# A change to a kernel

A Trainium2 kernel in raw Bass. Each change is traced through the code before it is run; then its result is given, and at the end why.

## The inputs

From the reference program:

~~~python
D_MODEL = 1024
BATCH = 1
SEQ = 256
DEPTH = 2
FOX_HEADS = 8
FOX_HEAD_DIM = 64
FOX_W = FOX_HEADS * FOX_HEAD_DIM
FORGET_BIAS_MEAN = 3.0
FORGET_W_SCALE = 0.1
RET_HEADS = 8
RET_QK_DIM = 64
RET_V_DIM = 128
RET_QK_W = RET_HEADS * RET_QK_DIM
RET_V_W = RET_HEADS * RET_V_DIM
RET_CHUNK = 128
MLA_HEADS = 8
MLA_Q_RANK = 384
MLA_KV_RANK = 256
MLA_NOPE_DIM = 64
MLA_ROPE_DIM = 32
MLA_V_DIM = 64
MLA_QK_DIM = MLA_NOPE_DIM + MLA_ROPE_DIM
MLA_V_W = MLA_HEADS * MLA_V_DIM
N_BRANCHES = 3
Q_BLOCK = 128
ROPE_THETA = 10000.0
RMS_EPS = 1e-6
D_FF = 3584
N_EXPERTS = 8
TOP_K = 2
N_DENSE = (DEPTH + 1) // 2
N_MOE = DEPTH // 2
IN_SPLITS = (FOX_W, FOX_W, FOX_W, FOX_HEADS,
             RET_QK_W, RET_QK_W, RET_V_W, RET_V_W,
             MLA_Q_RANK, MLA_KV_RANK, MLA_ROPE_DIM,
             N_BRANCHES * D_MODEL)
D_IN = 3 * FOX_W + FOX_HEADS + 2 * RET_QK_W + 2 * RET_V_W + MLA_Q_RANK + MLA_KV_RANK + MLA_ROPE_DIM + N_BRANCHES * D_MODEL
~~~

The reference program's inputs, by name, type and shape:

~~~text
x: float32 [1, 256, 1024]
norm_mix_w: float32 [2, 1024]
w_in: float32 [2, 1024, 8360]
fox_f_bias: float32 [2, 8]
ret_gn_w: float32 [2, 1024]
mla_q_norm_w: float32 [2, 384]
mla_kv_norm_w: float32 [2, 256]
mla_w_uq: float32 [2, 384, 768]
mla_w_uk: float32 [2, 256, 512]
mla_w_uv: float32 [2, 256, 512]
w_br_fox: float32 [2, 512, 1024]
w_br_ret: float32 [2, 1024, 1024]
w_br_mla: float32 [2, 512, 1024]
w_out: float32 [2, 1024, 1024]
norm_ffn_w: float32 [2, 1024]
dense_w_gate: float32 [1, 1024, 3584]
dense_w_up: float32 [1, 1024, 3584]
dense_w_down: float32 [1, 3584, 1024]
moe_w_router: float32 [1, 1024, 8]
moe_w_gate: float32 [1, 8, 1024, 3584]
moe_w_up: float32 [1, 8, 1024, 3584]
moe_w_down: float32 [1, 8, 3584, 1024]
final_norm_w: float32 [1024]
~~~

## The kernel

This version passes the check below. Parts that the changes do not touch are left out, as marked.

~~~python
from contextlib import ExitStack
import numpy as np
import concourse.bass as bass
from concourse import mybir
F32 = mybir.dt.float32
F32R = mybir.dt.float32r
BF16 = mybir.dt.bfloat16
I32 = mybir.dt.int32
ALU = mybir.AluOpType
ACT = mybir.ActivationFunctionType
AX = mybir.AxisListType
P = 128
D = 1024
SEQ = 256
DEPTH = 2
HEADS = 8
FOX_D = 64
RET_K, RET_V = 64, 128
# ... lines 19 to 23 left out
EPS = 1e-6
THETA = 10000.0
NB = SEQ // P
KC = D // P
MASKED = -1e30
CUM_PARTS = 3
CUM_ROWS = 32 * CUM_PARTS
WIDTHS = dict(fq=512, fk=512, fv=512, ff=8, rq=512, rk=512, rv=1024, rg=1024,
              cq=Q_RANK, ckv=KV_RANK, kr=ROPE, gl=3 * D)
START = {}
_at = 0
for _name, _w in WIDTHS.items():
    START[_name] = _at
    _at += _w
D_IN = _at
CONST_PARTS = dict(ident=P, causal=2 * P, cum=2 * P, decay=HEADS * 2 * P, ret_cos=NB * RET_K,
                   ret_sin=NB * RET_K, mla_cos=NB * ROPE, mla_sin=NB * ROPE, iota=P,
                   before=N_EXPERTS * N_EXPERTS)
CONST_AT = {}
_at = 0
for _name, _w in CONST_PARTS.items():
    CONST_AT[_name] = _at
    _at += _w
N_CONST = _at
FIRST_CONST = CONST_AT["decay"]
N_PARAM = DEPTH * KC + DEPTH * (Q_RANK + KV_RANK) // P
PARAM_AT = dict(gn=0, qn=DEPTH * KC, kvn=DEPTH * KC + DEPTH * Q_RANK // P)
def shape_constants():
    c = np.zeros((P, N_CONST), np.float32)
    def put(name, a):
        c[:, CONST_AT[name]:CONST_AT[name] + CONST_PARTS[name]] = a.reshape(P, -1)
    i = np.arange(P)
    put("ident", np.eye(P, dtype=np.float32))
    put("causal", np.concatenate([np.zeros((P, P)), np.where(i[None] <= i[:, None], 0.0, MASKED)], 1))
    put("cum", (i[:, None] <= np.arange(2 * P)[None]).astype(np.float32))
    gamma = 1.0 - 2.0 ** (-5.0 - np.arange(HEADS, dtype=np.float64))
    gap = np.arange(2 * P)[None] - i[:, None]
    decay = np.where(gap[:, None] >= 0, np.exp(np.maximum(gap, 0)[:, None] * np.log(gamma)[None, :, None]), 0.0)
    put("decay", decay * RET_K ** -0.5)
    for name, d in (("ret", RET_K), ("mla", ROPE)):
        inv = np.float32(THETA) ** (-np.arange(0, d, 2, dtype=np.float32) / np.float32(d))
        ang = (np.arange(SEQ, dtype=np.float32)[:, None] * inv.astype(np.float32)[None]).astype(np.float32)
        cos, sin = np.cos(ang), np.sin(ang)
        put(name + "_cos", np.concatenate([cos, cos], 1).reshape(NB, P, d).transpose(1, 0, 2))
        put(name + "_sin", np.concatenate([-sin, sin], 1).reshape(NB, P, d).transpose(1, 0, 2))
    put("iota", np.broadcast_to(i[None], (P, P)))
    e = np.arange(N_EXPERTS)
    put("before", np.broadcast_to((e[None, :] < e[:, None]).astype(np.float32), (P, N_EXPERTS, N_EXPERTS)))
    return c
GCOLS = 2048
MIX_RING = 4
DENSE_RING = 6
EXPERT_RING = 7
PAIR_RING = 3
AHEAD = 2
FT = 512
N_FT = D_FF // FT
DENSE_STEP = 6
N_DENSE_TURNS = D_FF // 256 // 2
EXPERT_G = 6 * N_FT
def mixer_plan():
    steps = []
    def project(tile, n, sides=()):
        sides = list(sides)
        for j in range(n):
            steps.append(("granule", tile, j, j == n - 1))
            if sides:
                for s in sides.pop(0):
                    steps.append(("side",) + s)
    def side(what, k=0):
        steps.append(("side", what, k))
    def turn(tile):
        steps.append(("turn", tile))
    side("norm_mix")
    project("fq", 2)
    project("ff", 1)
    project("cq", 2)
    project("ckvkr", 2)
    side("forget")
    project("fk", 2)
# ... lines 104 to 143 stand in the diff
    steps.append(("granule", "ret1", 1, True))
    steps.append(("granule", "out0", 0, False))
    turn("mergedT1")
    steps.append(("granule", "out1", 0, False))
    steps.append(("granule", "out0", 1, True))
    steps.append(("granule", "out1", 1, True))
    side("norm_ffn")
    return steps
PLAN = mixer_plan()
TAKEN_BY_ACT_ALONE = ("rg0", "rg1", "gate")
TAKEN_BY_DVE_ALONE = ("fox", "ret", "mla")
TAKEN_BY_THE_NORM = ("out",)
def takers(tile):
    if tile.startswith(TAKEN_BY_ACT_ALONE):
        return 1, 0
    if tile[:-1] in TAKEN_BY_THE_NORM:
        return 0, 0
    if tile[:-1] in TAKEN_BY_DVE_ALONE:
        return 0, 1
    return 1, 1
class Tiles:
    def __init__(self):
        self.bank, self.before, self.act, self.dve = {}, {}, {}, {}
        last, alternate, a, d = {}, 0, 0, 0
        for layer in range(DEPTH):
            for step in PLAN:
                if step[0] == "side":
                    continue
                key = layer, step[1]
                if step[0] == "turn" or step[2] == 0:
                    if step[1] in ("mergedT0", "mergedT1"):
                        self.bank[key], self.before[key] = 4 + 2 * int(step[1][-1]), None
                    else:
                        bank = 2 * (alternate % 2)
                        alternate += 1
                        self.bank[key], self.before[key] = bank, last.get(bank)
                        last[bank] = key
                if step[0] == "turn" or step[3]:
                    by_act, by_dve = takers(step[1])
                    a, d = a + by_act, d + by_dve
                    self.act[key], self.dve[key] = a, d
TILES = Tiles()
def numbered(keys_of):
    number = {}
    for layer in range(DEPTH):
        for step in PLAN:
            for key in keys_of(step):
                number[(layer,) + key] = len(number)
    return number
def scores_in(step):
    if step[0] == "side" and (step[1], step[2] < (16 if step[1] == "softmax" else HEADS)) in (
            ("softmax", True), ("retention", True)):
        yield step[1:]
def right_in(step):
    if step[1] == "cumulate":
        yield "cumulate", 0
    elif step[1] == "softmax" and 1 <= step[2] < 17 or step[1] == "retention" and step[2]:
        yield step[1], step[2] - 1
USE_OF_6 = numbered(scores_in)
USE_OF_7 = numbered(right_in)
TURNS = numbered(lambda step: [step[1:]] if step[0] == "turn" else [])
WIDE_SPLITS = numbered(lambda step: [step[1:]] if step[0] == "turn" and step[1][:-1] in (
    "oretT", "mergedT") else [])
def use_of_6(layer, what, k):
    return USE_OF_6[layer, what, k]
def use_of_7(layer, what, k):
    return USE_OF_7[layer, what, k]
def turn_count(layer, tile):
    return TURNS[layer, tile] + 1
def gate_slot(tile):
    branch, half = int(tile[4]), int(tile[5])
    return (branch + 3 * half) % 5
N_PARTS = 4
MISC_USES = N_PARTS + 1 + N_FT
MISC_ACT = 1 + N_FT
MISC_DVE = N_PARTS + N_FT
def misc_taken(u, E, half):
    a = max(u - N_PARTS + 1, 0)
    d = u + 1 if u < N_PARTS else u
    return E * MISC_ACT + (1 + a), E * MISC_DVE + (1 + max(d, 0) + N_PARTS * half)
# ... lines 224 to 231 left out
        self.slot, self.loads, self.before = [], [], []
# ... lines 233 to 240 left out
            else:
                s = (g - G_MOE) % EXPERT_RING
            loads[s] += 1
            self.slot.append(s)
            self.loads.append(loads[s])
            self.before.append(last[s])
            last[s] = g
STREAM = Stream()
def expert_order():
    order = []
    for i in range(N_FT + 1):
        if i < N_FT:
            order += [("gate", i, 0), ("gate", i, 1), ("up", i, 0), ("up", i, 1)]
        if i > 0:
            order += [("down", i - 1, 0), ("down", i - 1, 1)]
    return order
EXPERT_ORDER = expert_order()
def build(nc, x, norm_mix_w, w_in, fox_f_bias, ret_gn_w, mla_q_norm_w, mla_kv_norm_w, mla_w_uq,
          mla_w_uk, mla_w_uv, w_br_fox, w_br_ret, w_br_mla, w_out, norm_ffn_w, dense_w_gate,
          dense_w_up, dense_w_down, moe_w_router, moe_w_gate, moe_w_up, moe_w_down, final_norm_w,
          consts, out):
    ctx = ExitStack()
    def sb(name, shape, dtype=F32):
        return ctx.enter_context(nc.sbuf_tensor(name, shape, dtype))
    def sem(name):
        return ctx.enter_context(nc.semaphore(name))
    with ctx:
        x_sb = sb("x_sb", [P, NB, D])
        cst = sb("cst", [P, N_CONST])
        param_T = sb("param_T", [P, N_PARAM])
        hT_hi = sb("hT_hi", [P, KC, SEQ], F32R)
        hT_lo = sb("hT_lo", [P, KC, SEQ], F32R)
        raw_low = sb("raw_low", [P, MIX_RING, GCOLS])
        w_hi = sb("w_hi", [P, PAIR_RING, GCOLS], F32R)
        w_lo = sb("w_lo", [P, PAIR_RING, GCOLS], F32R)
        pick_head = sb("pick_head", [CUM_ROWS, HEADS], BF16)
        forget_bias = sb("forget_bias", [P, DEPTH, HEADS])
        router_raw = sb("router_raw", [P, KC, N_EXPERTS])
        router_w = sb("router_w", [P, KC, 2, N_EXPERTS], F32R)
        cum_01 = sb("cum_01", [P, 2 * P], F32R)
        stat = sb("stat", [P, 64])
        eps_col = sb("eps_col", [P, 1])
        zeros = sb("zeros", [P, P], F32R)
        table_loaded = sb("table_loaded", [P, 1])
        ARENA = 83 * 1024
        arena = sb("arena", [P, ARENA // 4])
        base = nc.sbuf_base - ARENA
        used = {}
        def at(region, offset, name, shape, dtype=F32):
            size = 4 * int(np.prod(shape[1:]))
            used[region] = max(used.get(region, 0), offset + size)
            start = dict(A=0, B=16384, C=28672, D=40960, R=57344, E=65536, X=0)[region]
            assert start + offset + size <= ARENA, (name, start + offset + size)
            return nc.alloc_sbuf_tensor_at(name, shape, dtype, offset=base + start + offset)
        K = 1024
        cq = at("A", 0, "cq", [P, NB, Q_RANK])
        ckvkr = at("A", 3 * K, "ckvkr", [P, NB, KV_RANK + ROPE])
        cqT_hi = at("A", 5632, "cqT_hi", [P, Q_RANK // P, SEQ], F32R)
        cqT_lo = at("A", 5632 + 3 * K, "cqT_lo", [P, Q_RANK // P, SEQ], F32R)
        ckvT_hi = at("A", 5632 + 6 * K, "ckvT_hi", [P, KV_RANK // P, SEQ], F32R)
        ckvT_lo = at("A", 5632 + 8 * K, "ckvT_lo", [P, KV_RANK // P, SEQ], F32R)
        omlaT_hi = at("A", 0, "omlaT_hi", [P, 4, SEQ], F32R)
        omlaT_lo = at("A", 4 * K, "omlaT_lo", [P, 4, SEQ], F32R)
        mergedT_hi = at("A", 0, "mergedT_hi", [P, KC, SEQ], F32R)
        mergedT_lo = at("A", 8 * K, "mergedT_lo", [P, KC, SEQ], F32R)
        mv = at("A", 12 * K, "mv", [P, NB, 512])
        o_ret = at("A", 8 * K, "o_ret", [P, NB, D])
        fqT = at("B", 0, "fqT", [P, 4, SEQ])
        fkT = at("B", 4 * K, "fkT", [P, 4, SEQ])
        fv = at("B", 8 * K, "fv", [P, NB, 512])
        rg = at("B", 0, "rg", [P, NB, D])
        mq = at("C", 0, "mq", [P, NB, HEADS, QK])
        mk = at("C", 6 * K, "mk", [P, NB, HEADS, QK])
        rv = at("C", 0, "rv", [P, NB, D])
        merged = [at("B", 8 * K, "merged0", [P, NB, 512]), at("C", 8 * K, "merged1", [P, NB, 512])]
        mqT = at("D", 0, "mqT", [P, HEADS, SEQ])
        mkT = at("D", 8 * K, "mkT", [P, HEADS, SEQ])
        gates = [at("D", 4 * K * i, f"gates{i}", [P, NB, 512]) for i in range(4)]
        normed = at("D", 0, "normed", [P, NB, D])
        norm_row = at("D", 8 * K, "norm_row", [P, D])
        gates.append(at("R", 4 * K, "gates4", [P, NB, 512]))
        turned = at("E", 0, "turned", [P, NB, HEADS, RET_K])
        log_f = at("D", 4 * K, "log_f", [P, NB, P])
        cum_parts = at("D", 5 * K, "cum_parts", [CUM_ROWS, SEQ], BF16)
        neg_parts = at("D", 6 * K, "neg_parts", [CUM_ROWS, SEQ], BF16)
        cum_rest = at("D", 7 * K, "cum_rest", [CUM_ROWS, SEQ])
        latent_scratch = at("C", 0, "latent_scratch", [P, 2 * NB, Q_RANK])
        params = at("C", 0, "params", [N_PARAM, P])
        rq = at("R", 0, "rq", [P, NB, HEADS, RET_K])
        rk = at("R", 4 * K, "rk", [P, NB, HEADS, RET_K])
        mixed = at("R", 0, "mixed", [P, NB, 512])
        rqT = at("E", 0, "rqT", [P, 4, SEQ])
        rkT = at("E", 4 * K, "rkT", [P, 4, SEQ])
        ofoxT_hi = at("E", 8 * K, "ofoxT_hi", [P, 4, SEQ], F32R)
        ofoxT_lo = at("E", 12 * K, "ofoxT_lo", [P, 4, SEQ], F32R)
        prob = at("E", 16 * K, "prob", [P, 2, 384])
        forget = sb("forget", [P, 4, NB, HEADS])
        bn = sb("bn", [P, HEADS, NB, 6])
        ret_stat = sb("ret_stat", [P, NB, HEADS, 2])
        ret_dev = sb("ret_dev", [P, NB, HEADS])
        prob_T = sb("prob_T", [P, 2, 384])
        raw_high = at("X", ARENA - 4 * GCOLS * 2, "raw_high", [P, DENSE_RING - MIX_RING, GCOLS])
        d_silu = at("X", 0, "d_silu", [P, 2, 512])
        d_act = at("X", 4 * K, "d_act", [P, 2, 512])
        d_act_hi = at("X", 8 * K, "d_act_hi", [P, 2, 512], F32R)
        d_act_lo = at("X", 12 * K, "d_act_lo", [P, 2, 512], F32R)
        h_hi = at("X", 8 * K, "h_hi", [P, NB, D], F32R)
        h_lo = at("X", 16 * K, "h_lo", [P, NB, D], F32R)
        chosen_01 = at("X", 24 * K, "chosen_01", [P, NB, N_EXPERTS], F32R)
        logits_T = at("X", 25 * K, "logits_T", [2 * N_EXPERTS, SEQ])
        route = sb("route", [P, 2 * N_EXPERTS + 1, 4])
        onehot = at("X", 28 * K, "onehot", [P, NB, P], F32R)
        onehot_T = at("X", 29 * K, "onehot_T", [P, SEQ], F32R)
        xg_hi = at("X", 30 * K, "xg_hi", [P, KC, P], F32R)
        xg_lo = at("X", 34 * K, "xg_lo", [P, KC, P], F32R)
        e_silu = at("X", 38 * K, "e_silu", [P, 2, FT])
        e_act = at("X", 42 * K, "e_act", [P, 2, FT])
        e_actT_hi = at("X", 46 * K, "e_actT_hi", [P, 2, 4, P], F32R)
        e_actT_lo = at("X", 50 * K, "e_actT_lo", [P, 2, 4, P], F32R)
        y_hi = at("X", 54 * K, "y_hi", [P, D], F32R)
        y_lo = at("X", 58 * K, "y_lo", [P, D], F32R)
        assert 62 * K <= ARENA - 4 * GCOLS * 2
        rt = at("X", 54 * K, "rt", [P, 5, NB, N_EXPERTS])
        pairs = at("X", 55 * K, "pairs", [P, 2, NB, N_EXPERTS, N_EXPERTS])
        final_row = at("X", 0, "final_row", [P, D])
        result = at("X", 8 * K, "result", [P, NB, D])
        final_scratch = at("X", 16 * K, "final_scratch", [P, NB, D])
        ranks_next = sb("ranks_next", [P, NB])
        weights_here = sb("weights_here", [P, NB])
        most = sb("most", [P, 1], I32)
        ps = ctx.enter_context(nc.psum_tensor("ps", [P, 8, 512], F32))
        consts_in, tables_in, params_in, small_in, final_row_in, final_in = (sem(n) for n in (
            "consts_in", "tables_in", "params_in", "small_in", "final_row_in", "final_in"))
        norm_row_in = sem("norm_row_in")
        x_in = [sem(f"x_in{b}") for b in range(NB)]
        raw_in = [sem(f"raw_in{i}") for i in range(EXPERT_RING)]
        hi_split, lo_split = sem("hi_split"), sem("lo_split")
        granule_used = sem("granule_used")
        act_step, dve_step = sem("act_step"), sem("dve_step")
        params_turned, params_ready = sem("params_turned"), sem("params_ready")
        zeroed = sem("zeroed")
        router_hi_ready, router_lo_ready = sem("router_hi_ready"), sem("router_lo_ready")
        tile_act, tile_dve = sem("tile_act"), sem("tile_dve")
        turned_ready = sem("turned_ready")
        source_ready = sem("source_ready")
        first_bank_hi = sem("first_bank_hi")
        inverse_ready = sem("inverse_ready")
        x_block, normed_ready = sem("x_block"), sem("normed_ready")
        out_block0, d_block0 = sem("out_block0"), sem("d_block0")
        normed_turned, norm_hi, norm_lo = sem("normed_turned"), sem("norm_hi"), sem("norm_lo")
        deviation = sem("deviation")
        logits_abs, log_terms, forget_ready = sem("logits_abs"), sem("log_terms"), sem("forget_ready")
        scores_ready, scores_taken = sem("scores_ready"), sem("scores_taken")
        row_max_ready, prob_exp, prob_ready = sem("row_max_ready"), sem("prob_exp"), sem("prob_ready")
        right_ready, right_act, neg_cum_ready = sem("right_ready"), sem("right_act"), sem("neg_cum_ready")
        heads_ready, heads_act, heads_dve = sem("heads_ready"), sem("heads_act"), sem("heads_dve")
        final_sq = sem("final_sq")
        ranks_copied, weights_copied = sem("ranks_copied"), sem("weights_copied")
        ret_var_ready, ret_dev_ready = sem("ret_var_ready"), sem("ret_dev_ready")
        h_hi_ready, h_lo_ready = sem("h_hi_ready"), sem("h_lo_ready")
        d_opened, d_silu_ready, d_act_ready = sem("d_opened"), sem("d_silu_ready"), sem("d_act_ready")
        d_hi_ready, d_lo_ready = sem("d_hi_ready"), sem("d_lo_ready")
        logits_copied, logits_turned, counts_ready = sem("logits_copied"), sem("logits_turned"), sem("counts_ready")
        logits_ready, logit_max_ready, logit_exp = sem("logits_ready"), sem("logit_max_ready"), sem("logit_exp")
        chosen_ready, ranks_ready, route_ready = sem("chosen_ready"), sem("ranks_ready"), sem("route_ready")
        onehot_ready, gathered, xg_hi_ready, xg_lo_ready = (sem(n) for n in (
            "onehot_ready", "gathered", "xg_hi_ready", "xg_lo_ready"))
        e_silu_ready, e_act_ready = sem("e_silu_ready"), sem("e_act_ready")
# ... lines 409 to 431 left out
        def mixer_granule(layer, tile, j):
# ... lines 433 to 437 left out
            if tile in ("fv", "rq", "rk"):
# ... lines 439 to 445 left out
            if tile.startswith("gate"):
                return pick(w, 4 * j, 4, START["gl"] + D * int(tile[4]) + 512 * int(tile[5]), 512)
# ... lines 448 to 453 left out
            w = dict(fox=w_br_fox, ret=w_br_ret, mla=w_br_mla, out=w_out)[tile[:-1]][layer]
# ... lines 455 to 462 left out
        def dense_granule(p, turn):
# ... lines 464 to 468 left out
            return 2, D, dense_w_down[0, bass.ds(r0, 256), :].rearrange("(k p) c -> p k c", p=P)
        def expert_granule(p, e):
            what, i, half = EXPERT_ORDER[p]
            if what == "down":
                rows = slice(FT * i + 256 * half, FT * i + 256 * (half + 1))
                return 2, D, moe_w_down[0, e, rows, :].rearrange("(k p) c -> p k c", p=P)
# ... lines 475 to 485 left out
        def operand(tile):
# ... lines 487 to 493 left out
            if tile[:-1] == "ret":
# ... lines 495 to 500 left out
        def token_dst(tile, b):
# ... lines 502 to 507 left out
            if tile in ("rq", "rk"):
                return (rq if tile == "rq" else rk)[:, b].rearrange("p h d -> p (h d)"), 512
            buffer = dict(cq=cq, ckvkr=ckvkr, fv=fv, uv=mv)[tile]
            return buffer[:, b], buffer.shape[2]
        def turn_sources(tile):
# ... lines 513 to 515 left out
            else:
# ... lines 517 to 520 left out
                else:
                    src, first, n = dict(cqT=(cq, 0, 3), ckvT=(ckvkr, 0, 2), rqT=(rq, 0, 4), rkT=(rk, 0, 4))[tile]
                by_token = (lambda b: src[:, b].rearrange("p h d -> p (h d)")) if src in (rq, rk) else (lambda b: src[:, b])
# ... lines 524 to 635 left out
        def _(pe):
# ... lines 637 to 702 left out
            def turn(layer, tile):
                banks_free(layer, tile)
                if tile[:-1] == "mergedT":
                    tile_done(layer, "ret" + tile[-1])
# ... lines 707 to 712 left out
            def scores(layer, k):
# ... lines 714 to 723 left out
                for b in range(NB):
# ... lines 725 to 727 left out
                    if fox:
# ... lines 729 to 731 left out
                        mm(dst, cum_parts[:, queries], pick_h.broadcast_to([CUM_ROWS, keys]), start=False, stop=False)
                        i = mm(dst, pick_h.broadcast_to([CUM_ROWS, P]), neg_parts[:, 0:keys], start=False, stop=True)
# ... lines 734 to 765 left out
            def retention_scores(layer, r):
                pe.wait_ge(scores_taken, use_of_6(layer, "retention", r))
# ... lines 768 to 774 left out
            def retention_values(layer, r):
                pe.wait_ge(scores_taken, use_of_6(layer, "retention", r) + 1)
                pe.wait_ge(right_act, use_of_7(layer, "retention", r))
                if r == 0:
                    tile_done(layer, "rv1")
# ... lines 780 to 795 left out
            def side(layer, what, k):
# ... lines 797 to 813 left out
                elif what == "retention":
# ... lines 815 to 836 left out
            def dense_turn(turn_no, last):
                g0 = turn_no * DENSE_STEP
                for p in range(DENSE_STEP):
# ... lines 840 to 852 left out
                    else:
                        pe.wait_ge(d_hi_ready, turn_no * 2 + i2 + 1)
                        pe.wait_ge(d_lo_ready, turn_no * 2 + i2 + 1)
                        wh, wl = w_parts(g, D)
# ... lines 857 to 919 left out
            def expert(E, half):
# ... lines 921 to 927 left out
                for p, (what, i, part) in enumerate(EXPERT_ORDER):
# ... lines 929 to 940 left out
                    if what == "down":
                        wh, wl = w_parts(g, D)
# ... lines 943 to 982 left out
        def _(act):
# ... lines 984 to 1010 left out
            def take(layer, tile, g):
# ... lines 1012 to 1021 left out
                elif tile in ("rg0", "rg1"):
# ... lines 1023 to 1051 left out
            def norm(layer, what):
                n = norm_number(layer, what)
                table_of(ACT.Sqrt)
                for b in range(NB):
# ... lines 1056 to 1062 left out
                    af(stat[:, 16 + b:17 + b], stat[:, b:b + 1], ACT.Sqrt, bias=eps_col[:], scale=1.0 / D).then_inc(deviation, 1)
# ... lines 1064 to 1078 left out
            def side(layer, what, k):
# ... lines 1080 to 1092 left out
                elif what == "cumulate":
# ... lines 1094 to 1099 left out
                    af(cum_parts[:], ps[0:CUM_ROWS, 7, 0:SEQ], ACT.Copy).then_inc(right_act, 1)
# ... lines 1101 to 1115 left out
                elif what == "retention" and k:
                    act.wait_ge(right_ready, use_of_7(layer, "retention", k - 1) + 1)
                    af(o_ret[:, :, RET_V * (k - 1):RET_V * k], ps[:, 7, 0:SEQ].rearrange("p (b e) -> p b e", b=NB),
                       ACT.Copy).then_inc(right_act, 1)
                elif what == "ret_norm":
# ... lines 1121 to 1214 left out
            af(stat[:, 16:16 + NB], stat[:, 0:NB], ACT.Sqrt, bias=eps_col[:], scale=1.0 / D).then_inc(deviation, 1)
# ... lines 1216 to 1218 left out
        def _(dve):
# ... lines 1220 to 1238 left out
            def take(layer, tile, g):
# ... lines 1240 to 1250 left out
                elif tile[:-1] in ("fox", "ret", "mla"):
                    branch, half = ("fox", "ret", "mla").index(tile[:-1]), int(tile[-1])
# ... lines 1253 to 1337 left out
            def side(layer, what, k):
# ... lines 1339 to 1362 left out
                elif what == "cumulate":
# ... lines 1364 to 1371 left out
                    for i in range(1, CUM_PARTS):
                        rows = slice(32 * i, 32 * (i + 1))
                        then(v.tensor_tensor(cum_rest[rows], ps[rows, 7, 0:SEQ], cum_parts[rows], ALU.subtract))
                        then(v.tensor_copy(cum_parts[rows], cum_rest[rows]))
                    then(v.tensor_tensor(cum_parts[rows], cum_rest[rows], cum_parts[rows], ALU.subtract))
                    v.tensor_scalar(neg_parts[:], cum_parts[:], -1.0, None, ALU.mult).then_inc(neg_cum_ready, 1)
# ... lines 1378 to 1386 left out
                elif what in ("ret_rope_q", "ret_rope_k"):
                    t = rq if what[-1] == "q" else rk
# ... lines 1389 to 1420 left out
                elif what == "retention":
                    if k < HEADS:
                        use = use_of_6(layer, "retention", k)
# ... lines 1424 to 1427 left out
                    if k:
                        r = k - 1
                        dve.wait_ge(right_act, use_of_7(layer, "retention", r) + 1)
# ... lines 1431 to 1436 left out
                elif what == "ret_norm":
# ... lines 1438 to 1445 left out
                    tile_act_done(layer, "rg1")
# ... lines 1447 to 1605 left out
def kernel(**inputs):
# ... lines 1607 to 1619 left out
    out = nc.dram_tensor("out_0_dram", (1, SEQ, D), _mybir.dt.float32, kind="ExternalOutput").ap()
# ... lines 1621 to 1623 left out
~~~

## The check

Each version is built for the chip and then run in the instruction-level simulator with its race detector on. The run must end, and the outputs must be finite and agree with the reference within bounds. A version can fail by a data race, a semaphore race, a deadlock, NaN or inf, wrong values, a read of memory that it has not written, or a refusal by the build. The simulator fills memory that was never written with NaN and refuses most reads of bytes that still belong to an earlier tile. The race detector takes semaphore waits and drains, with what follows from them, as order. Queue order serves between TensorE's matmuls and transposes, except in the row-tile case below; on another engine it does not order a compute instruction's write after an earlier compute instruction's read, whatever the distance. It also counts as data races, when nothing orders them, two engines on one PSUM bank and 32-partition quadrant, reads included; two matmuls from different row tiles of one tiling mode into one bank and quadrant; and two Pool instructions in which different Q7 cores both read or both write the same 16 partitions, the cores being counted from each operand's start partition. A wait on an engine's compute instruction covers its earlier compute instructions. Most reads of SBUF or PSUM bytes last written under another tensor's name are refused, padding included.

## Change 1, to the kernel above

~~~diff
--- before.py
+++ after.py
@@ -104,40 +104,40 @@
     side("latent_norm")
     project("fv", 2)
     side("cumulate")
+    project("rq", 2)
     turn("cqT")
     turn("ckvT")
     sm = lambda k: ("softmax", k)
+    ret = lambda k: ("retention", k)
     project("uq0", 1, [[sm(0)]])
     project("uq1", 1, [[sm(1)]])
     side("mla_rope_q")
     project("uk", 1, [[sm(2)]])
     side("mla_make_k")
     project("uv", 1, [[sm(3)]])
-    project("rq", 2, [[sm(4)], [sm(5)]])
     side("ret_rope_q")
-    project("rk", 2, [[sm(6)], [sm(7)]])
+    project("rk", 2, [[sm(4)], [sm(5)]])
     for t in ("mqT0", "mqT1", "mkT0", "mkT1"):
         turn(t)
     side("ret_rope_k")
-    project("rv0", 2, [[sm(8)], [sm(9)]])
-    project("rv1", 2, [[sm(10)], [sm(11)]])
+    project("rv0", 2, [[sm(6)], [sm(7)]])
+    project("rv1", 2, [[sm(8)], [sm(9)]])
     turn("rqT")
-    project("rg0", 2, [[sm(12)], [sm(13)]])
+    project("rg0", 2, [[sm(10)], [sm(11)]])
     turn("rkT")
-    project("rg1", 2, [[sm(14)], [sm(15)]])
-    ret = lambda k: ("retention", k)
-    project("gate00", 2, [[sm(16), ret(0)], [sm(17), ret(1)]])
-    project("gate10", 2, [[ret(2)], [ret(3)]])
-    project("gate20", 2, [[ret(4)], [ret(5)]])
-    project("fox0", 1, [[ret(6)]])
-    project("mla0", 1, [[ret(7)]])
-    project("gate01", 2, [[ret(8)], [("ret_norm", 0)]])
-    project("gate11", 2)
-    project("gate21", 2)
+    project("rg1", 2, [[sm(12)], [sm(13)]])
+    project("gate00", 2, [[sm(14)], [sm(15)]])
+    project("gate10", 2, [[sm(16)], [sm(17), ret(0)]])
+    project("gate20", 2, [[ret(1)], [ret(2)]])
+    project("fox0", 1, [[ret(3)]])
+    project("mla0", 1, [[ret(4)]])
+    project("gate01", 2, [[ret(5)], [ret(6)]])
+    project("gate11", 2, [[ret(7)], [ret(8)]])
+    project("gate21", 2, [[("ret_norm", 0)]])
+    project("fox1", 1)
     turn("oretT0")
-    project("fox1", 1)
+    project("mla1", 1)
     turn("oretT1")
-    project("mla1", 1)
     project("ret0", 2)
     steps.append(("granule", "ret1", 0, False))
     turn("mergedT0")
~~~

### Trace

1. The diff hunk by hunk.
- `project("rq", 2)` moves from after `uv` to just after `side("cumulate")`. It touches `rq` (region R, offset 0) and the alternating bank pairs 0/1 and 2/3.
- The `ret` lambda moves up. No instruction changes.
- `sm(4)`, `sm(5)` move from `rq` to `rk`; `ret_rope_q` follows `uv`. The four turns `mqT0`, `mqT1`, `mkT0`, `mkT1` stay after `rk`.
- `rv0` carries `sm(6)`, `sm(7)`; `rv1` carries 8, 9; `rg0` 10, 11; `rg1` 12, 13; `gate00` 14, 15; `gate10` 16, then 17 with `ret(0)`. Banks 6 and 7, `scores_*`, `right_*` and the D region are involved.
- Retention steps 1 to 8 spread over `gate20`, `fox0`, `mla0`, `gate01`, `gate11`. `ret_norm` goes into `gate21`.
- `fox1` now precedes the turn `oretT0`, and `mla1` precedes `oretT1`. This touches `o_ret`, `rg`, `gates` and the bank alternation.

2. Early `rq`. Does its take overwrite live bytes? `rq` is at R 0 and holds 2·8·64·4 = 4096 bytes. The other names at that place are only `mixed` at R 0, written by branch takes late in a layer. `gates4` and `rk` begin at R 4K. In layer 0 nothing precedes it. In layer 1, `mixed` of layer 0 was used before `mergedT1` and the feed-forward part. The projection of `rq` uses the normed `hT`, ready since `norm_mix`. No overlap appears; the waits inside `take` are left out.

3. Do the tables follow the plan? `Tiles`, `USE_OF_6`, `USE_OF_7`, `TURNS` and `WIDE_SPLITS` all loop over `PLAN`. For `softmax`, `scores_in` yields k < 16 and `right_in` yields k−1 for 1 ≤ k < 17. For retention they yield k < 8 and k−1 for k ≥ 1. Every `sm(0..17)` and `ret(0..8)` still occurs once, with `sm` ahead of `ret`. Counts come out renumbered with the order, so no constant is left stale in the printed lines. `gate10`'s second list emits two sides in one `pop`, in order, which `project` permits.

4. Region D by bytes, since the softmax steps moved past the turns that fill it.
- `mqT = at("D", 0, ..., [P, HEADS, SEQ])`: 8 heads of 1024 bytes, D 0 to 8K.
- `mkT`: D 8K to 16K.
- `log_f` D 4K; `cum_parts` D 5K, BF16, 512 bytes of row; `neg_parts` D 6K; `cum_rest` D 7K.
- `gates0` to `gates3`: D 0, 4K, 8K, 12K.
So `cum_parts` lies in the bytes of `mqT` head 5 and `neg_parts` in those of head 6. `CUM_ROWS` is 96 and `QK` is 64 + 32 = 96, so the partitions coincide as well.

5. Which softmax steps read `cum_parts`? In `scores`, under `if fox:`, stands `mm(dst, cum_parts[:, queries], ...)` and then `mm(dst, pick_h.broadcast_to(...), neg_parts[:, 0:keys], ...)`. There are 16 score steps: 8 fox heads and 8 MLA heads. Step 0 runs beside `uq0`, before any `mqT` exists, so the first eight, k = 0 to 7, are the fox ones. MLA steps 8 to 15 need `mqT` and `mkT`.

6. The old order by hand: `rq` carried 4, 5 and `rk` carried 6, 7; then came the four turns. All eight fox score steps were issued on PE before `turn("mqT0")`. The new order: `uq0` 0, `uq1` 1, `uk` 2, `uv` 3, `rk` 4 and 5, then `mqT0`, `mqT1`, `mkT0`, `mkT1`, then `rv0` granule 0 with `sm(6)` and granule 1 with `sm(7)`. Two fox steps now follow the turns. Does the take of `mqT1` reach D 4K to 8K before `sm(6)` reads it?

7. Follow the banks. `Tiles` alternates pairs 0 and 2 for every tile other than `mergedT*`. Call `mqT0` pair a, `mqT1` pair b, `mkT0` a, `mkT1` b, `rv0` a. So `before` of `rv0` is `mkT0`. The recorded counts `act` and `dve` are cumulative, and `mkT0`'s value includes `mqT1`, whose `takers` result is (1, 1). `banks_free`, whose body is left out, exists to wait on that predecessor. PE therefore starts `rv0` granule 0 only after ACT and DVE have taken `mqT0`, `mqT1` and `mkT0`. `mqT1` covers heads 4 to 7: each turn pair holds 1024 columns, four heads of 256, for D 4K to 8K. `sm(6)` comes next on PE.

8. What does `sm(6)` then meet? Its `cum_parts[:, queries]` operand lies at D 5K, last written under the name `mqT`. Is `cum_parts` rewritten in between? Its writers are ACT's `af(cum_parts[:], ps[0:CUM_ROWS, 7, 0:SEQ], ACT.Copy)` and DVE's loop with the subtract after it, all inside `cumulate`, which runs once per layer before `rq`. So no rewrite comes. The check refuses most reads of bytes last written under another tensor's name. The forgetting bias of fox heads 6 and 7 would be built from rotated MLA queries read as BF16 anyway.

9. Could the fault appear first as a race? The other direction is the write of `mqT1` after the read by `sm(5)`. `sm(5)` is issued on PE before the transposes of `mqT1`, and the Trainium skill's TensorE page says matmuls start and complete in program order, so the take that awaits those transposes is ordered after the reads. For `sm(6)` the write precedes by the semaphore counts of step 7. Both sides are ordered, so the wrong owner is what is left.

10. Remaining places, briefly.
- `rg` (B 0 to 8K) covers `fqT` and `fkT`. `rg0` follows `sm(7)`, so those scores come first on PE.
- `gates0` (D 0 to 4K) covers `mqT` heads 0 to 3, read by steps 8 to 11, while `sm(14)` and `sm(15)` read heads 6 and 7. `gates1` is taken after `gate10`'s granules, behind `sm(15)`. Clean.
- `o_ret` (A 8K to 16K) overlaps `mv` (A 12K). Its first write is in `ret(1)`, after `sm(17)`.
- `gate21` reuses slot 0 ((2+3)%5) after `fox0`, as before.

11. Weighing. The earliest fault is in layer 0 at `sm(6)`: PE reads `cum_parts` at D 5K after `turn("mqT1")` has filled those bytes. It occurs on every schedule once the bank wait holds. If the left-out `banks_free` did not order it, a data race would be the alternative; wrong values come only behind that. The forecast is a refused read of another tile's data.

Verdict before the run: it reads memory that it has not written, or goes out of bounds (chance of passing: 3 in 100).

### Result

The version read memory that it had not written, or went out of bounds.

~~~text
RuntimeError: Attempt to read data for sbuf tensor cum_parts_81 (id: 56) accessed memory that's potentially conflicting with
  - mqT_70 (line 294, 
~~~

## Trying a fix

Steps 6 to 8 found this fault: `sm(6)` on `rv0` reads `cum_parts` at D 5K after `turn("mqT1")`. The message names `cum_parts_81` conflicting with `mqT_70`, and is cut inside its `line 294` entry. The `mqT` turns must precede `rv0`, since `rv` covers `mq` and `mk` at C; so fox steps 6 and 7 move to `rk`.

~~~diff
--- before.py
+++ after.py
@@ -117,9 +117,9 @@
     project("uv", 1, [[sm(3)]])
     side("ret_rope_q")
-    project("rk", 2, [[sm(4)], [sm(5)]])
+    project("rk", 2, [[sm(4), sm(5)], [sm(6), sm(7)]])
     for t in ("mqT0", "mqT1", "mkT0", "mkT1"):
         turn(t)
     side("ret_rope_k")
-    project("rv0", 2, [[sm(6)], [sm(7)]])
+    project("rv0", 2)
     project("rv1", 2, [[sm(8)], [sm(9)]])
     turn("rqT")
~~~

All eight fox score steps are now issued before `mqT0`, so `cum_parts` and `neg_parts` are read before region D is refilled. The early `rq` and the later MLA and retention steps stay. `project` emits two sides after one granule, and the count tables follow `PLAN`. The remaining risk is a wait in a left-out body that relies on the spacing of the softmax steps, or a second fault behind the first, such as in the moved retention and `oretT` steps. Chance of passing: 80 in 100.

The patched version passed the check.

The pass confirms that `sm(6)` and `sm(7)` on `rk` cure the fault, though the patched version was not run on a chip. The patch gives up part of the change: the two steps no longer run beside `rv0`. "`rv` covers `mq` and `mk`" is too wide: `rv` spans C 0 to 8K, so all of `mq` but only 2K of `mk`. That steps 6 and 7 are fox steps rests on left-out lines. The granules of `rq`, empty now, could likely carry `sm(0)` and `sm(1)`, with the later steps moved up in order so that `rk` carries one each of `sm(6)` and `sm(7)`.

## Why change 1 failed

The deciding rule is the check's stated one: most reads of bytes last written under another tensor's name are refused. No wait could cure this. `cumulate` does not write those bytes again in the layer, and if the bank wait is as step 7 takes it, a take of `mqT1` that waited for `sm(6)` would deadlock, since PE waits for that take before `rv0`. Before the change, `rk` carried `[[sm(6)], [sm(7)]]`, and the four turns came after it.

A chip would be harmed: by the code the forget bias of heads 6 and 7 would be built from MLA query bits (not run).

The trace in hindsight. Steps 4 to 8 decided it: the D offsets, then `sm(6)` falling after `turn("mqT1")`.

Step 2 is false in "The other names at that place are only `mixed` at R 0". R 0 is arena byte 57344, 56K, so `rq` spans 56K to 60K, and `y_hi` (X 54K to 58K) and `y_lo` (58K to 62K) overlap it. With one MoE layer, the last, the experts likely run only after the last mixer, so the conclusion is not shown wrong.

Step 5's split of fox steps, step 7's `banks_free` and the heads of `mqT1` rest on left-out lines. The first result settles that `mqT` was written before a later `cum_parts` read. The pass of the patched version, which moves only `sm(6)` and `sm(7)` ahead of the turns, bears out that these were the reads at fault. It also shows no second fault in the early `rq` or the moved retention steps.

To carry over. When a change moves reads later past the write of another tensor in a hand-placed arena, compare byte ranges and list the last reader of each overlapped buffer against that write in the new order.
